# A change to a kernel

A Trainium2 kernel in raw Bass. Each change is traced through the code before it is run; then its result is given, and at the end why.

## The inputs

From the reference program:

~~~python
D_MODEL = 1024
BATCH = 1
SEQ = 256
DEPTH = 2
POOL_WINDOWS = (2, 4, 8, 16)
POOL_GROUP = 128
POOL_WIDTH = POOL_GROUP * len(POOL_WINDOWS)
ATTN_HEADS = 8
HEAD_DIM = 64
ATTN_WIDTH = ATTN_HEADS * HEAD_DIM
MOBA_BLOCK = 256
MOBA_TOPK = 3
Q_CHUNK = 64
RNN_BLOCKS = 10
RNN_BLOCK = 128
RNN_WIDTH = RNN_BLOCKS * RNN_BLOCK
RNN_CONV = 4
RG_C = 8.0
D_FF = 2816
FFN_CONV = 3
EPS = 1e-6
NEG_INF = -1e30
N_EVEN = (DEPTH + 1) // 2
N_ODD = DEPTH // 2
DEPTH_2 = 1
N_BRANCH = 4
D_MIX = D_MODEL // N_BRANCH
HEAD_A = 64
H_A = D_MIX // HEAD_A
LORA_W = 32
LORA_A = 32
LORA_V = 32
LORA_G = 64
LNX_EPS = 64e-5
CHUNK = 128
GROUP_B = 64
G_B = D_MIX // GROUP_B
CONV_K = 3
GROUP_D = 16
G_D = D_MIX // GROUP_D
N_STATE = 64
D_FF_2 = 4 * D_MODEL
LN_EPS = 1e-5
A_COLS = 3 * D_MIX + LORA_W + LORA_A + LORA_G
B_COLS = 2 * D_MIX
C_COLS = 3 * D_MIX
D_COLS = D_MIX
GATE_COLS = N_BRANCH * D_MODEL
OFF_B = A_COLS
OFF_C = OFF_B + B_COLS
OFF_D = OFF_C + C_COLS
OFF_G = OFF_D + D_COLS
def setup_inputs(seed=0):
    out = dict(first_inputs(seed))
    for name, value in second_inputs(seed + 1).items():
        if name != "x":
            out[name + "_2"] = value
    return out
def setup_inputs(seed=0):
    import zlib
    import numpy as np
    out = dict(_drawn_inputs(seed))
    spreads = {}
    factors = {'pa_q_gain': 5.107,
     'pa_k_gain': 5.546,
     'rg_conv_b': 2.992,
     'rg_b_a': 64.0,
     'rg_b_x': 47.717,
     'ffn_conv_b': 5.204,
     'rwkv_w2_2': 8.0,
     'rwkv_a0_2': 8.0,
     'rwkv_a2_2': 4.32,
     'rwkv_kk_2': 26.56,
     'rwkv_ka_2': 6.289,
     'rwkv_rk_2': 3.112,
     'rwkv_lnx_w_2': 8.0,
     'rwkv_lnx_b_2': 64.0,
     'sg_ln_w_2': 8.0,
     'sg_ln_b_2': 64.0,
     'sg_bs_2': 7.443,
     's5_a_re_2': 64.0,
     's5_a_im_2': 64.0,
     's5_b_re_2': 64.0,
     's5_b_im_2': 64.0,
     's5_c_re_2': 64.0,
     's5_c_im_2': 64.0,
     's5_log_dt_2': 64.0}
    for name, (base, spread) in spreads.items():
        noise = np.random.default_rng([zlib.crc32(name.encode()), seed]).standard_normal(out[name].shape)
        drawn = base * np.exp(spread * noise) if base else spread * noise
        out[name] = __import__('jax').numpy.asarray(drawn.astype(out[name].dtype))
    for name, factor in factors.items():
        out[name] = (out[name] * factor).astype(out[name].dtype)
    return out
~~~

## The kernel

This version passes the check below. Parts that the changes do not touch are left out, as marked.

~~~python
from contextlib import ExitStack
import concourse.bass as bass
import numpy as np
from concourse import mybir
F32 = mybir.dt.float32
F32R = mybir.dt.float32r
ALU = mybir.AluOpType
ACT = mybir.ActivationFunctionType
AX = mybir.AxisListType.X
MUL, ADD, SUB, MAX, MIN = ALU.mult, ALU.add, ALU.subtract, ALU.max, ALU.min
T = 256
TWO_PI = 6.283185307179586
ROUND = 12582912.0
VECS = [
    ("norm_mix0", 8), ("norm_mix1", 8), ("norm_ffn0", 8), ("norm_ffn1", 8), ("pool_scale", 4),
    ("q_gain", 1), ("k_gain", 1), ("rg_cw", 40), ("rg_cb", 10), ("rg_ba", 10), ("rg_bx", 10),
# ... lines 17 to 61 left out
    st = np.zeros((128, 4, 8))
    for j in range(4):
        st[:, j] = (2 * j + i // 64)[:, None] == np.arange(8)[None, :]
    c["cmask"] = st.reshape(128, 32)
    return [np.concatenate([np.asarray(c[n], np.float32) for n, _ in names], 1) for names in (CONSTS, CONSTS2)]
def split8(nk):
# ... lines 68 to 74 stand in the diff
    [("ffn_w_in0", 0), ("ffn_w_in0", 22), ("ffn_w_in0", 1)],
    [("rg_w_in", 10), ("rg_w_in", 11), ("rg_w_in", 12)],
    [("ffn_w_in1", 0), ("ffn_w_in1", 22), ("ffn_w_in1", 1)],
# ... lines 78 to 84 stand in the diff
    3, ("V",), ("S", 6), ("P", 5), ("T", 4), 2, ("O", 0), ("S", 7), ("P", 6), ("T", 5), ("A",), 1, ("O", 1), ("P", 7), ("T", 6),
    ("A",), 0, ("T", 7), ("O", 2), ("G", 3), ("A",), ("G", 2), ("A",), ("O", 3), ("G", 1), ("A",), ("G", 0), ("A",),
]
def weight_order():
    o = []
    def whole(w, nk, ms):
        for m in ms:
# ... lines 92 to 106 left out
    for l in range(2):
# ... lines 108 to 113 left out
        if l == 0:
            for n in range(2):
                for m in range(10):
                    whole("rg_w_in", 8, (m + 10 - 10 * n,))
                    if m in ADA_RG[n]:
# ... lines 119 to 143 left out
class Signal:
# ... lines 145 to 148 left out
    def up(self, key, by=1):
        self.n += by
        self.at[key] = self.n
        return self.sem, by
    def alias(self, key):
        self.at[key] = self.n
    def wait_ge(self, e, key=None):
        if not Signal.dry:
            v, k = self.n if key is None else self.at[key], (id(e), id(self))
            if Signal.passed.get(k, 0) < v:
                Signal.passed[k] = v
                e.wait_ge(self.sem, v)
class Blank:
    def then_inc(self, *_):
        return self
# ... lines 164 to 167 left out
def build(nc, d, out):
    with ExitStack() as ctx:
        cnt = [0]
        def alloc(stack, name, shape, dt=F32):
            cnt[0] += 1
            return stack.enter_context(nc.sbuf_tensor(f"{name}_{cnt[0]}", shape, dt))
        def signal(name):
            return Signal(ctx.enter_context(nc.semaphore("s_" + name)))
        ps = [ctx.enter_context(nc.psum_tensor(f"ps{i}", [128, 512], F32)) for i in range(8)]
# ... lines 177 to 198 left out
        cf = alloc(ctx, "cf", [128, 8, 10])
# ... lines 200 to 231 left out
        gate = alloc(st, "gate", [128, 10, T])
        xr = alloc(st, "xr", [128, 10, T])
        rr = alloc(st, "rr", [128, 10, T])
        ii = alloc(st, "ii", [128, 10, T])
        yh = alloc(st, "yh", [128, 10, T], F32R)
        yl = alloc(st, "yl", [128, 10, T], F32R)
        wab = alloc(st, "wab", [128, 20, 128])
        xl = alloc(st, "xl", [128, 3, T])
        sc = alloc(st, "sc", [128, 4, T])
# ... lines 241 to 304 left out
        def P(name, i=0, n=1):
            return vec[:, VOFF[name] + i:VOFF[name] + i + n]
# ... lines 307 to 310 left out
        cfr = [cf[:, n, :] for n in range(8)]
# ... lines 312 to 326 left out
        gslot, turns, before, held = {}, 0, {}, [None] * 3
# ... lines 328 to 340 left out
        high, low, through = signal("high"), signal("low"), signal("through")
        square, sum_v, sum_g, stat = signal("square"), signal("sum_dve"), signal("sum_pool"), signal("stat")
        mean, root, scaled, hhigh, hlow = (signal(n) for n in ("mean", "root", "scaled", "hhigh", "hlow"))
# ... lines 344 to 348 left out
        rg_pe, rg_act, rg_dve, rg_pool = signal("rg_pe"), signal("rg_act"), signal("rg_dve"), signal("rg_pool")
# ... lines 350 to 355 left out
        where = {}
# ... lines 357 to 369 left out
        def tensor_program(e):
# ... lines 371 to 373 left out
            def mm(o, l, r, start=True, stop=True):
                return e.matmul(o, l, r, start=start, stop=stop)
            def take(key):
                while spin[0] % 8 in held:
                    spin[0] += 1
                b = spin[0] % 8
                spin[0] += 1
                if b in freed:
                    s, ev = freed.pop(b)
                    s.wait_ge(e, ev)
                held.add(b)
                where[key] = b
                return ps[b]
            def give(key, s, ev):
                b = where[key]
                held.discard(b)
                freed[b] = s, ev
# ... lines 391 to 405 left out
            def project(w, ms, n):
                linear(w, ms, lambda k: (hh[:, k, 0:T], hl[:, k, 0:T]), 8, lambda k: hlow.wait_ge(e, (n, "scaled", k)))
# ... lines 408 to 425 left out
            def stats(n):
# ... lines 427 to 429 left out
                square.wait_ge(e, (n, 7))
# ... lines 431 to 458 left out
            def mod_turn():
                r, ada["late"] = ada["late"], None
                if r is not None:
                    p = take(("mod", r))
                    ada_act.wait_ge(e, r)
                    for q in range(4):
                        t = e.transpose(p[:, q * 128:q * 128 + 128], mrow[:, q * 128:q * 128 + 128], ident)
                    t.then_inc(*ada_pe.up(r))
                    give(("mod", r), ada_dve, ("mod", r))
            def pool_attn():
# ... lines 469 to 478 left out
                def row_stats():
# ... lines 480 to 482 left out
                    square.wait_ge(e, (0, 7))
# ... lines 484 to 502 left out
                def spread(g):
                    p = take(("b", g))
# ... lines 505 to 510 left out
                def values():
                    for z in range(2):
                        p = take(("vt", z))
# ... lines 514 to 518 left out
                def pool_out(g):
                    p = take(("po", g))
# ... lines 521 to 524 left out
                def scores(hd):
                    j, r = hd // 2, 64 * (hd % 2)
                    p = take(("s", hd))
# ... lines 528 to 533 left out
                def turn_p(hd):
                    p = take(("t", hd))
# ... lines 536 to 540 left out
                def values_of(j):
                    p = take(("o", j))
# ... lines 543 to 557 left out
                def also(m):
                    if m == 2:
                        mod_turn()
                residual(1, "pa_w_out", 8, pair(pah, pal), lambda k: at_dve.wait_ge(e, ("pal", k)), also, (4, 5, 6, 3, 2, 7, 1, 0))
            def conv_ffn(l):
# ... lines 563 to 569 left out
                give((w, 2), ff_dve, (l, "u", 2))
                for m in range(2, 22):
                    if m > 2:
                        project(w, [m], n)
                        give((w, m), ff_dve, (l, "u", m))
                    project(w, [m + 22], n)
# ... lines 576 to 593 stand in the diff
                for m in range(3, 10):
                    if m == 3:
                        project("rg_w_in", [13, 14], 2)
                    elif m > 4:
                        project("rg_w_in", [m + 10], 2)
                    give(("rg_w_in", m + 10), rg_dve, ("x", m))
                    for i in RI[m]:
                        ri(i)
                    if m in ADA_RG[0]:
# ... lines 603 to 610 stand in the diff
                        ri(i)
                outs = [take(("rg_w_out", m)) for m in range(8)]
                at = [(k, m) for k in range(8) for m in range(8)] + [(k, m) for m in range(8) for k in (8, 9)]
                for k, m in at:
                    c = number["rg_w_out", 0, k]
                    j = turn[c] % NS
                    low.wait_ge(e, c)
                    rg_dve.wait_ge(e, ("yl", k))
                    o, a, z = outs[m][:, 0:T], whi[j][:, m, :], wlo[c % NR][:, m, :]
                    mm(o, a, yh[:, k, :], k == 0, False)
                    mm(o, a, yl[:, k, :], False, False)
                    t = mm(o, z, yh[:, k, :], False, k == 9)
                    if k == 9:
                        t.then_inc(*rg_pe.up(("out", m)))
# ... lines 625 to 627 left out
            def y_of(m, n):
                c = number["yw", m, YW[n][0]]
                p = take(("yw", m, n))
# ... lines 631 to 637 left out
            def mixers():
# ... lines 639 to 653 left out
                def merge(m, n):
                    c = 19 + 8 * n + m
                    project("w_in", [c], 4)
                    give(("w_in", c), mx_act, ("gate", m, n))
                    if n:
                        y_of(m, n)
                def sg():
                    p = take("sg_mean")
# ... lines 662 to 667 left out
                    p = take("sg_var")
# ... lines 669 to 674 left out
                    p = take("sg_turn")
# ... lines 676 to 682 left out
                    for j in range(2):
                        p = take(("sg_mix", j))
# ... lines 685 to 892 left out
        def scalar_program(e):
            split = [0]
            ada = [0]
            def act(o, i, func, scale=1.0, bias=0.0, acc=None):
                return e.activation(o, i, func, bias=bias, scale=scale, accum_out=acc)
# ... lines 898 to 911 left out
            def out_of(w, m, nk=8):
                through.wait_ge(e, tail(w, m, nk))
                return ps[where[w, m]][:, 0:T]
# ... lines 915 to 930 left out
            def high_of_h(n, m):
                last_h = {1: ("pa_w_in", 0), 2: ("ffn_w_in0", 43), 3: ("rg_w_in", 9), 4: ("ffn_w_in1", 43), 5: ("w_in", 26)}
                if n and m == 0:
                    through.wait_ge(e, tail(*last_h[n]))
                    if n > 3:
                        ada_dve.wait_ge(e, "gsc")
                        sh = mod[:, 24 * (n - 4):24 * (n - 4) + 8].unsqueeze(2).to_broadcast([128, 8, 2])
                        act(hh[:, :, T:T + 2], sh, ACT.Copy).then_inc(*hhigh.up((n, "shift")))
                act(hh[:, m, 0:T], x[:, m, :], ACT.Copy, gain(n, m)).then_inc(*hhigh.up((n, m)))
            def h_tiles(n):
                stats(n)
                for k in range(8):
# ... lines 943 to 951 left out
                    act(hh[:, k, 0:T], r, ACT.Copy).then_inc(*hhigh.up((n, "scaled", k)))
# ... lines 953 to 964 left out
            def mod_step():
# ... lines 966 to 970 left out
                if k == 7:
# ... lines 972 to 974 left out
                    act(mrow[:, :], ps[where["ada", r]][:, :], ACT.Copy).then_inc(*ada_act.up(r))
            def s5_params():
                dt, mag, ph = cpar[0], cpar[2], cpar[3]
                act(dt, P("s_ldt", 0, 8), ACT.Exp).then_inc(*par_act.up("dt"))
                par_dve.wait_ge(e, "mag")
                act(mag, mag, ACT.Exp).then_inc(*par_act.up("mag"))
# ... lines 981 to 999 left out
            def pool_attn():
# ... lines 1001 to 1003 left out
                def column(c):
                    feed(tail("pa_w_in", c))
                    if 3 < c < 12:
# ... lines 1007 to 1009 left out
                        act(sq[:, a, :], out_of("pa_w_in", c), ACT.Square).then_inc(*at_act.up(("sq", c)))
                        at_dve.wait_ge(e, "gq")
                        act(qk[:, c - 4, :], out_of("pa_w_in", c), ACT.Copy, gq[:, :] if c < 8 else P("k_gain")).then_inc(*at_act.up(("qk", c - 4)))
                    elif c > 11:
                        act(vf[:, c - 12, :], out_of("pa_w_in", c), ACT.Copy).then_inc(*at_act.up(("v", c - 12)))
                    if c == 8:
                        stats(0)
                        at_dve.wait_ge(e, "var")
                        act(tk[:, 1, :], tk[:, 0, :], ACT.Sqrt).then_inc(*at_act.up("root"))
                def sums(g):
                    at_dve.wait_ge(e, ("hm", g))
                    act(iv[:, g, :], iv[:, g, :], ACT.Sqrt).then_inc(*at_act.up(("hr", g)))
                    if g == 0:
                        act(cpar[15], P("c", 0, 8), ACT.Sigmoid).then_inc(*ada_act.up("sig"))
                def spread(g):
# ... lines 1025 to 1027 left out
                    for z in range(2):
                        i = iv[:, g, z * 8:z * 8 + 8].rearrange("p (j s) -> p j s", j=2)[:, :, 2:4].unsqueeze(3).to_broadcast([128, 2, 2, 64])
                        t = act(ivk[:, z, :, :].rearrange("p j (s d) -> p j s d", s=2), i, ACT.Copy)
                    t.then_inc(*at_act.up(("ivk", g)))
                def values():
                    for z in range(2):
                        at_dve.wait_ge(e, "tk")
                        at_pe.wait_ge(e, ("vt", z))
                        act(vt[:, z, :], ps[where["vt", z]][:, :], ACT.Copy, tk[:, 1, 2 * z:2 * z + 1]).then_inc(*at_act.up(("vt", z)))
                def scores(hd):
                    s = sm[:, hd, :]
                    at_dve.wait_ge(e, ("max", hd))
                    act(L[:, hd, 0:128], L[:, hd, 0:128], ACT.Exp, bias=s[:, 0:1], acc=s[:, 2:3])
                    act(L[:, hd, 128:384], L[:, hd, 128:384], ACT.Exp, bias=s[:, 1:2], acc=s[:, 3:4]).then_inc(*at_act.up(("exp", hd)))
                def turn_p(hd):
                    at_pe.wait_ge(e, ("t", hd))
                    act(PT[:, hd, :], ps[where["t", hd]][:, 0:384], ACT.Copy).then_inc(*at_act.up(("PT", hd)))
                def pool_out(g):
                    at_pe.wait_ge(e, ("po", g))
                    act(pah[:, g, :], ps[where["po", g]][:, 0:T], ACT.Copy, P("pool_scale", g)).then_inc(*at_act.up(("pah", g)))
                def values_of(j):
                    at_pe.wait_ge(e, ("o", j))
                    act(pah[:, 4 + j, :], ps[where["o", j]][:, 0:T], ACT.Copy).then_inc(*at_act.up(("pah", 4 + j)))
# ... lines 1051 to 1057 left out
            def conv_ffn(l):
# ... lines 1059 to 1066 left out
                def behind(m):
                    if m >= 2:
                        k = m - 2
                        ff_dve.wait_ge(e, (l, "mul", k))
                        act(hidh[l][:, k, :], zg_[:, k % 3, :], ACT.Copy).then_inc(*ff_act.up((l, "hi", k)))
                    if 1 <= m <= 22:
# ... lines 1073 to 1075 left out
                        act(z, z, ACT.Gelu_apprx_tanh).then_inc(*ff_act.up((l, "gelu", k)))
                for m in range(22):
# ... lines 1078 to 1080 left out
                    else:
                        feed(tail(w, m))
                        last_tap(zu_, "u", m, out_of(w, m), m)
# ... lines 1084 to 1086 left out
                    else:
                        feed(tail(w, m + 22))
                        last_tap(zg_, "g", m + 22, out_of(w, m + 22), m)
# ... lines 1090 to 1094 left out
                def also(m):
                    next(steps, None)
                    if l == 0 and m == 3:
                        rg_dve.wait_ge(e, "c1")
                        act(cfr[1], cfr[1], ACT.Exp).then_inc(*rg_act.up("c1"))
                residual(2 * l + 2, f"ffn_w_out{l}", 22, also)
            def rglru():
                stat.wait_ge(e, 2)
                e.dma_start(wab[:, :, :], d["rg_wab"]).then_inc(*wab_in.up("all", 16))
                h_tiles(2)
                def last_tap(m):
                    if m < 3:
# ... lines 1107 to 1140 stand in the diff
                    for i in RI[m]:
# ... lines 1142 to 1162 stand in the diff
                            gather(3, m)
                            high_of_h(3, m)
                    feed(number["rg_w_out", 0, k])
                feed(first(3))
            def mixers():
# ... lines 1168 to 1174 left out
                def column(m):
                    feed(tail("w_in", m))
                    if m < 7:
                        o = lo_[:, :] if m == 6 else (fr, fk, fv)[m // 2][:, m % 2, :]
                        rw_dve.wait_ge(e, ("lift", m) if m in lifted else "omu")
                        act(o, lifted[m] if m in lifted else out_of("w_in", m), ACT.Copy, omu[:, m:m + 1]).then_inc(*rw_act.up(("mix", m)))
                    elif m < 11:
                        act((gu, gv)[(m - 7) // 2][:, (m - 7) % 2, :], out_of("w_in", m), ACT.Gelu_apprx_tanh).then_inc(*sg_act.up(("in", m - 7)))
                    elif m < 15:
                        act((cb, cc_)[(m - 11) // 2][:, (m - 11) % 2, :], out_of("w_in", m), ACT.Copy).then_inc(*sv_act.up(("in", m - 11)))
# ... lines 1185 to 1188 left out
                    else:
                        act(yd[:, m - 17, :], out_of("w_in", m), ACT.Copy).then_inc(*s5_act.up(("u", m - 17)))
                def merge(m, n):
                    c = 19 + 8 * n + m
                    feed(tail("w_in", c))
                    if n == 0:
                        s5_dve.wait_ge(e, ("turned back", m))
                        act(ga[:, m, :], out_of("w_in", c), ACT.Sigmoid).then_inc(*mx_act.up(("gate", m, 0)))
# ... lines 1197 to 1201 left out
                    act(gt[i], out_of("w_in", c), ACT.Sigmoid).then_inc(*mx_act.up(("gate", m, n)))
                    c = number["yw", m, YW[n][0]]
                    feed(c)
                    if n == 3:
# ... lines 1206 to 1208 left out
                        act(gt[j], ps[where["yw", m, n]][:, T:2 * T], ACT.Sigmoid).then_inc(*mx_act.up(("glu", m)))
                def gather_branches(m):
                    feed(number["yw", m, 0])
                    mx_dve.wait_ge(e, ("merged", m))
                    act(mgh[:, m, :], ga[:, m, :], ACT.Copy).then_inc(*mx_act.up(("mh", m)))
                def sg():
                    yield
                    sg_dve.wait_ge(e, "var")
                    act(me[:, 0, :], me[:, 0, :], ACT.Sqrt).then_inc(*sg_act.up("root"))
                    yield
                    sg_pe.wait_ge(e, "turn")
                    act(gvT[:, :, :], ps[where["sg_turn"]][:, :].rearrange("p (z c) -> p z c", z=2), ACT.Copy).then_inc(*sg_act.up("turn"))
                    yield
                    yield
                def s5():
                    for _ in range(9):
                        yield
                    for hf in range(2):
                        s5_dve.wait_ge(e, ("y", hf))
                        act(yd[:, hf, :], yd[:, hf, :], ACT.Gelu_apprx_tanh).then_inc(*s5_act.up("y"))
                    yield
                def rwkv():
                    rw_dve.wait_ge(e, ("shift", 6))
                    act(lo_[0:32, :], lo_[0:32, :], ACT.Tanh).then_inc(*rw_act.up("tanh"))
                    act(lo_[64:128, :], lo_[64:128, :], ACT.Sigmoid).then_inc(*rw_act.up("lg_in"))
                    yield
                    rw_pe.wait_ge(e, "lora")
                    for j in range(2):
                        o = slice(j * T, j * T + T)
                        act(ld[:, j, :], ps[where["lw"]][:, o], ACT.Sigmoid, bias=P("w0", j)).then_inc(*rw_act.up(("lw", j)))
                        act(aa[:, j, :], ps[where["la"]][:, o], ACT.Sigmoid, bias=P("a0", j)).then_inc(*rw_act.up(("la", j)))
                    rw_act.alias("lw")
                    rw_act.alias("la")
                    act(fg, ps[where["lg"]][:, 0:512].rearrange("p (j t) -> p j t", j=2), ACT.Copy).then_inc(*rw_act.up("lg"))
                    yield
                    rw_dve.wait_ge(e, "en")
                    act(en[:, :], en[:, :], ACT.Exp).then_inc(*rw_act.up("en"))
                    act(Rt[:, :, :], cs[:, :, :], ACT.Exp).then_inc(*rw_act.up("rt"))
                    rw_dve.wait_ge(e, "ld")
                    rw_act.wait_ge(e, "rt")
                    act(cs[:, :, :], cs[:, :, :], ACT.Exp, -1.0).then_inc(*rw_act.up("cs"))
                    act(ld, ld, ACT.Exp).then_inc(*rw_act.up("ld"))
# ... lines 1251 to 1253 left out
                    act(fe, ps[where["kk"]][:, 0:512].rearrange("p (j t) -> p j t", j=2), ACT.Sqrt).then_inc(*rw_act.up("kk"))
# ... lines 1255 to 1257 left out
                    for nm, dst in (("b", BT), ("k", KT), ("v", VT)):
                        rw_pe.wait_ge(e, ("T", nm))
                        act(dst[:, :, :], ps[where["T", nm]][:, 0:512].rearrange("p (z c) -> p z c", z=2), ACT.Copy).then_inc(*rw_act.up(("T", nm)))
# ... lines 1261 to 1263 left out
                    for lv in range(1, 6):
                        for z in range(2):
                            rw_pe.wait_ge(e, ("Q", lv, z))
                            act(Q[:, z, :, :], ps[where["Q", lv, z]][:, :].rearrange("p (h t) -> p h t", h=4), ACT.Copy).then_inc(*rw_act.up(("Q", lv, z)))
                        yield
                        yield
                    for z in range(2):
                        rw_pe.wait_ge(e, ("U0", z))
                        act(U0[:, z, :], ps[where["U0", z]][:, 0:256], ACT.Copy).then_inc(*rw_act.up(("U0", z)))
                    yield
                    for c in range(4):
# ... lines 1275 to 1278 left out
                        act(SA[rows, z, :], ps[where["SA", c]][rows, 0:256], ACT.Copy).then_inc(*rw_act.up(("SA", c)))
# ... lines 1280 to 1282 left out
                    for j in range(2):
                        rw_pe.wait_ge(e, ("o", j))
                        act(o_[:, j, :], ps[where["wkv", j]][:, 0:T], ACT.Copy).then_inc(*rw_act.up(("o", j)))
# ... lines 1286 to 1288 left out
                    act(fe, fe, ACT.Sqrt).then_inc(*rw_act.up("ln_root"))
# ... lines 1290 to 1302 left out
            def relu_ffn():
                stat.wait_ge(e, 5)
                h_tiles(5)
                def high_of(m):
                    ff_act.wait_ge(e, (2, "sq", m))
                    act(hid2h[:, m, :], zz[:, m % 4, :], ACT.Copy).then_inc(*ff_act.up((2, "hi", m)))
                for m in range(32):
                    feed(tail("ffn_w1", m))
                    r = zz[:, m % 4, :]
                    if m < 3:
                        ff_dve.wait_ge(e, (2, "lift", m))
                        act(r, r, ACT.Relu, bias=shw[:, m:m + 1]).then_inc(*ff_act.up((2, "relu", m)))
                    else:
                        if m > 3:
                            ff_dve.wait_ge(e, (2, "lo", m - 4))
                        act(r, out_of("ffn_w1", m), ACT.Relu).then_inc(*ff_act.up((2, "relu", m)))
# ... lines 1319 to 1326 left out
            act(dmy[:, :], dmy[:, :], ACT.Sqrt).then_inc(*at_act.up("dummy"))
# ... lines 1328 to 1352 left out
        def vector_program(e):
            split = [0]
            ada = {"n": 0, "late": None}
            def tt(o, a, b, op):
                return e.tensor_tensor(o, a, b, op)
            def ts(o, a, s1, s2, op0, op1=None):
                return e.tensor_scalar(o, a, s1, None, op0) if s2 is None else e.tensor_scalar(o, a, s1, s2, op0, op1)
            def stt(o, a, s, b, op0, op1):
                return e.scalar_tensor_tensor(out=o, in0=a, scalar=s, in1=b, op0=op0, op1=op1)
            def low_of(lo, src, hi):
                return tt(lo, src, hi.bitcast(F32), SUB)
# ... lines 1364 to 1375 left out
            def out_of(w, m, nk=8):
                through.wait_ge(e, tail(w, m, nk))
                return ps[where[w, m]][:, 0:T]
# ... lines 1379 to 1440 left out
            def mod_turn():
                r, ada["late"] = ada["late"], None
                if r is not None:
                    o = mod[:, 16 * r:16 * r + 16].rearrange("p (g q) -> p g q", q=4)
                    a_ = P("ada_b", 16 * r, 16).rearrange("p (g q) -> p g q", q=4)
                    ada_pe.wait_ge(e, r)
                    i_ = ps[where["mod", r]][:, :].rearrange("p (q g s) -> p g q s", g=4, s=32)[:, :, :, 0]
                    tt(o, i_, a_, ADD).then_inc(*ada_dve.up(("mod", r)))
# ... lines 1449 to 1453 left out
            def s5_params():
# ... lines 1455 to 1469 left out
                for v in (c1, c2, TWO_PI - c1 - c2):
                    par_dve.wait_ge(e)
                    stt(c[6], c[7], -v, c[6], MUL, ADD).then_inc(*par_dve.up(("off", v)))
# ... lines 1473 to 1515 left out
                for n in range(8):
# ... lines 1517 to 1524 left out
                    stt(a, C("iota"), c[14][:, n:n + 1], a, MUL, ADD).then_inc(*par_dve.up(("a", n)))
# ... lines 1526 to 1533 left out
            def pool_attn():
                ts(gq[:, :], P("q_gain"), 0.125, None, MUL).then_inc(*at_dve.up("gq"))
                def column(c):
                    feed(tail("pa_w_in", c))
                    if c < 4:
                        mean.wait_ge(e, ("rst", 0))
                        tt(u[:, c, 16:], out_of("pa_w_in", c), rst[:, :], MUL).then_inc(*at_dve.up(("u", c)))
                    if c == 8:
                        row_stats()
                def row_stats():
# ... lines 1544 to 1549 left out
                    root.wait_ge(e, 0)
                    e.reciprocal(rst[:, :], rst[:, :]).then_inc(*mean.up(("rst", 0)))
                    at_act.wait_ge(e, "root")
# ... lines 1553 to 1572 left out
                def scores(hd):
# ... lines 1574 to 1578 left out
                    stt(L[:, hd, 0:128], p[:, 0:128], iv[:, g, a:a + 1], dms[hd][:, 0:128], MUL, ADD)
                    stt(L[:, hd, 128:384], p[:, 128:384], iv[:, g, 8 + a:9 + a], dms[hd][:, 128:384], MUL, ADD).then_inc(*at_dve.up(("L", hd)))
# ... lines 1581 to 1590 left out
                def pool_out(g):
                    at_act.wait_ge(e, ("pah", g))
                    stt(pal[:, g, :], ps[where["po", g]][:, 0:T], P("pool_scale", g), pah[:, g, :].bitcast(F32), MUL, SUB).then_inc(*at_dve.up(("pal", g)))
                def values_of(j):
                    at_act.wait_ge(e, ("pah", 4 + j))
                    low_of(pal[:, 4 + j, :], ps[where["o", j]][:, 0:T], pah[:, 4 + j, :]).then_inc(*at_dve.up(("pal", 4 + j)))
# ... lines 1597 to 1602 left out
                def also(m):
                    next(steps, None)
                    if m == 2:
                        mod_turn()
                residual(1, "pa_w_out", 8, also)
            def decay():
                c = cfr
# ... lines 1610 to 1615 left out
                rg_act.wait_ge(e, "c1")
# ... lines 1617 to 1626 left out
                    rg_dve.wait_ge(e)
                    tt(c[3], c[3], c[2], MUL).then_inc(*rg_dve.up("c3"))
                    rg_dve.wait_ge(e)
                    ts(c[3], c[3], 1.0 / n, None, ADD).then_inc(*rg_dve.up("c3"))
                rg_dve.wait_ge(e)
                tt(c[3], c[3], c[1], MUL).then_inc(*rg_dve.up("c3"))
# ... lines 1633 to 1640 stand in the diff
            def conv_ffn(l):
                w = f"ffn_w_in{l}"
                zu_, zg_ = zu[l], zg[l]
                stat.wait_ge(e, 2 * l + 1)
                h_tiles(2 * l + 1)
                for i in range(3):
                    lift(zl[l][:, i, :], 2 * l + 1, i).then_inc(*ff_dve.up((l, "lift", i)))
                def taps(z, nm, m, src, slot):
                    ff_act.wait_ge(e, (l, nm, slot))
                    stt(z[:, slot % 3, 1:], src[:, 0:T - 1], P(f"ffn_cw{l}", 44 + m), z[:, slot % 3, 1:], MUL, ADD).then_inc(*ff_dve.up((l, nm, "mid", slot)))
                    ff_dve.wait_ge(e)
                    stt(z[:, slot % 3, 2:], src[:, 0:T - 2], P(f"ffn_cw{l}", m), z[:, slot % 3, 2:], MUL, ADD).then_inc(*ff_dve.up((l, nm, slot)))
                def behind(m):
                    if m >= 2:
                        k = m - 2
                        ff_act.wait_ge(e, (l, "hi", k))
                        low_of(hidl[l][:, k, :], zg_[:, k % 3, :], hidh[l][:, k, :]).then_inc(*ff_dve.up((l, "lo", k)))
                    if 1 <= m <= 22:
                        k = m - 1
                        z = zg_[:, k % 3, :]
                        ff_act.wait_ge(e, (l, "gelu", k))
                        tt(z, z, zu_[:, k % 3, :], MUL).then_inc(*ff_dve.up((l, "mul", k)))
                for m in range(22):
                    if m > 1:
                        feed(tail(w, m))
                    taps(zu_, "u", m, out_of(w, m) if m > 1 else zl[l][:, 2 * m, :], m)
                    if m:
                        feed(tail(w, m + 22))
                    taps(zg_, "g", m + 22, out_of(w, m + 22) if m else zl[l][:, 1, :], m)
# ... lines 1670 to 1675 stand in the diff
                    next(steps, None)
                    mod_turn()
                    if l == 0 and m in (2, 4):
                        next(decays)
                    if l == 1 and m == 0:
                        for n, nm in enumerate(("norm_mix2", "norm_ffn2")):
                            ada_dve.wait_ge(e)
                            stt(gsc[:, n, :], mod[:, 24 * n + 8:24 * n + 16], 1.0, P(nm, 0, 8), ADD, MUL).then_inc(*ada_dve.up("gsc"))
                residual(2 * l + 2, f"ffn_w_out{l}", 22, also)
            def rglru():
                stat.wait_ge(e, 2)
                def taps(m):
                    src = xl[:, m, :] if m < 3 else out_of("rg_w_in", m + 10)
                    rg_act.wait_ge(e, ("x", m))
                    for s in (1, 2, 3):
# ... lines 1691 to 1714 stand in the diff
                for m in range(3):
                    taps(m)
# ... lines 1717 to 1743 stand in the diff
                            add_to_x(3, m, ps[where["rg_w_out", m]][:, 0:T])
                            if m:
                                low_of_h(3, m - 1)
                        low_of_h(3, 7)
                    feed(number["rg_w_out", 0, k])
                feed(first(3))
            def mixers():
# ... lines 1751 to 1760 left out
                def column(m):
                    feed(tail("w_in", m))
                    if m < 7:
                        o = lo_[:, :] if m == 6 else (fr, fk, fv)[m // 2][:, m % 2, :]
                        p = lifted[m] if m in lifted else out_of("w_in", m)
                        rw_dve.wait_ge(e)
                        rw_act.wait_ge(e, ("mix", m))
                        stt(o[:, 1:], p[:, 0:T - 1], P("mu", m), o[:, 1:], MUL, ADD).then_inc(*rw_dve.up(("shift", m)))
                    elif 14 < m < 17:
                        j = m - 15
                        p = out_of("w_in", m)
# ... lines 1772 to 1775 left out
                        for s in (1, 2):
                            stt(y[:, s:], ci[:, 0:T - s], P("cw", (2 - s) * 2 + j), y[:, s:], MUL, ADD).then_inc(*sv_dve.up(("tap", j, s)))
                            sv_dve.wait_ge(e)
                        tt(y, y, cb[:, j, :], MUL).then_inc(*sv_dve.up("y"))
                def merge(m, n):
# ... lines 1781 to 1791 left out
                    mx_act.wait_ge(e, ("gate", m, n))
                    p = ps[where["yw", m, n]][:, 0:T]
                    if n == FIRST:
                        tt(pm[:, m, :], p, g, MUL).then_inc(*mx_dve.up(("prod", m, n)))
                        mx_dve.alias(("sum", m, n))
# ... lines 1797 to 1800 left out
                def gather_branches(m):
# ... lines 1802 to 1805 left out
                    mx_act.wait_ge(e, ("gate", m, 0))
# ... lines 1807 to 1809 left out
                    for k in {0: (), 7: (6, 7)}.get(m, (m - 1,)):
                        mx_act.wait_ge(e, ("mh", k))
                        low_of(mgl[:, k, :], ga[:, k, :], mgh[:, k, :]).then_inc(*mx_dve.up(("ml", k)))
                def sg():
# ... lines 1814 to 1824 left out
                    sg_act.wait_ge(e, "root")
                    e.reciprocal(me[:, 0, :], me[:, 0, :]).then_inc(*sg_dve.up("inv"))
                    sg_dve.wait_ge(e)
                    for j in range(2):
                        stt(gv[:, j, :], gv[:, j, :], P("sglw", j), me[:, 0, :], MUL, MUL).then_inc(*sg_dve.up(("norm", j)))
# ... lines 1830 to 1842 left out
                def s5():
# ... lines 1844 to 1861 left out
                    stt(cc[:, 1, :, :], cc[:, 1, :, :], -1.0, cd[:, 0, :, :], MUL, SUB).then_inc(*s5_dve.up("c"))
# ... lines 1863 to 1873 left out
                    for i in range(8):
# ... lines 1875 to 1895 left out
                        if i == 4:
                            s5_pe.wait_ge(e, ("y", 3))
                            stt(yd[:, 0, :], yd[:, 0, :], P("s_d", 0), ps[where["s5y", 0]][:, 0:T], MUL, ADD).then_inc(*s5_dve.up(("y", 0)))
                        yield
                    s5_pe.wait_ge(e, ("y", 7))
                    stt(yd[:, 1, :], yd[:, 1, :], P("s_d", 1), ps[where["s5y", 1]][:, 0:T], MUL, ADD).then_inc(*s5_dve.up(("y", 1)))
                    yield
                def rwkv():
# ... lines 1904 to 1916 left out
                    c4 = cs[:, :, :].rearrange("p j (c t) -> p (j c) t", t=64)
# ... lines 1918 to 2099 left out
                e.tensor_tensor(ii[:, m, :], ii[:, m, :], xr[:, m, :], MUL).then_inc(*rg_pool.up(("ix", m)))
# ... lines 2101 to 2153 left out
def lay(i):
# ... lines 2155 to 2180 left out
    o["rg_w_in"] = tiles(a["rg_w_in"][0])
# ... lines 2182 to 2196 left out
    sc = np.stack([a["s5_c_re_2"][0], a["s5_c_im_2"][0]]).reshape(2, 8, 2, 16, 64)
# ... lines 2198 to 2213 left out
~~~

## The check

Each version is built for the chip and then run in the instruction-level simulator with its race detector on. The run must end, and the outputs must be finite and agree with the reference within bounds. A version can fail by a data race, a semaphore race, a deadlock, NaN or inf, wrong values, a read of memory that it has not written, or a refusal by the build. The simulator fills memory that was never written with NaN and refuses most reads of bytes that still belong to an earlier tile. The race detector takes semaphore waits and drains, with what follows from them, as order. Queue order serves between TensorE's matmuls and transposes, except in the row-tile case below; on another engine it does not order a compute instruction's write after an earlier compute instruction's read, whatever the distance. It also counts as data races, when nothing orders them, two engines on one PSUM bank and 32-partition quadrant, reads included; two matmuls from different row tiles of one tiling mode into one bank and quadrant; and two Pool instructions in which different Q7 cores both read or both write the same 16 partitions, the cores being counted from each operand's start partition. A wait on an engine's compute instruction covers its earlier compute instructions. Most reads of SBUF or PSUM bytes last written under another tensor's name are refused, padding included.

## Change 1, to the kernel above

~~~diff
--- before.py
+++ after.py
@@ -68,7 +68,7 @@
     n = -(-nk // 8)
     return [nk // n + (i < nk % n) for i in range(n)]
 ADA_IN = ((), (2, 5, 8, 11, 14, 17, 19, 21))
-ADA_RG = ((5, 7, 9), (1, 3, 5, 7, 8))
+ADA_RG = ((5, 7, 9), (1, 3, 5, 7, 9))
 YW = ((0, 2), (2, 2), (4, 2), (6, 4))
 EARLY = [
     [("pa_w_in", 4)],
@@ -78,7 +78,8 @@
     [("w_in", 6), ("w_in", 2), ("w_in", 3)],
     [("ffn_w1", 0), ("ffn_w1", 1), ("ffn_w1", 2)],
 ]
-RI = ((), (), (), (), (), (), (0, 1), (2, 3), (4, 5), (6,), (7,), (8,), (9,)) + ((),) * 7
+RI = ((), (), (), (), (), (0, 1), (2,), (3, 4), (5,), (6, 7), (8, 9)) + ((),) * 9
+FOURS = ((0, 4), (4, 8), (8, 10))
 ATTN = [
     4, 8, 5, 9, 6, ("N", 0), 10, ("B", 0), 7, ("S", 0), 11, ("S", 1), ("P", 0), 12, ("N", 1), ("S", 2), ("P", 1), ("T", 0),
     13, ("B", 1), ("S", 3), ("P", 2), ("T", 1), ("A",), 14, ("S", 4), ("P", 3), ("T", 2), 15, ("S", 5), ("P", 4), ("T", 3), ("A",),
@@ -576,18 +577,19 @@
                     give((w, m + 22), ff_dve, (l, "g", m))
                     if m in ADA_IN[l]:
                         mod_step()
+                    if m == 4:
+                        mod_turn()
                 def also(m):
                     mod_turn()
                 residual(2 * l + 2, f"ffn_w_out{l}", 22, pair(hidh[l], hidl[l]), lambda k: ff_dve.wait_ge(e, (l, "lo", k)), also)
             def rglru():
                 def ri(m):
-                    p, p2 = take(("r", m)), take(("i", m))
+                    p = take(("ri", m))
                     wab_in.wait_ge(e, "all")
                     rg_dve.wait_ge(e, ("x", m))
-                    mm(p[:, 0:T], wab[:, m, :], xr[:, m, :]).then_inc(*rg_pe.up(("r", m)))
-                    mm(p2[:, 0:T], wab[:, 10 + m, :], xr[:, m, :]).then_inc(*rg_pe.up(("i", m)))
-                    give(("r", m), rg_act, ("r", m))
-                    give(("i", m), rg_act, ("i", m))
+                    mm(p[:, 0:T], wab[:, m, :], xr[:, m, :])
+                    mm(p[:, T:2 * T], wab[:, 10 + m, :], xr[:, m, :]).then_inc(*rg_pe.up(("i", m)))
+                    give(("ri", m), rg_act, ("i", m))
                 early(2)
                 for m in range(3):
                     give(("rg_w_in", m + 10), rg_dve, ("lift", m))
@@ -603,8 +605,7 @@
                         mod_step()
                 for m in range(10):
                     project("rg_w_in", [m], 2)
-                    give(("rg_w_in", m), rg_act, ("gate", m))
-                    mod_turn()
+                    give(("rg_w_in", m), rg_act, ("gate" if m < 5 else "gelu", m))
                     if m in ADA_RG[1]:
                         mod_step()
                     for i in RI[m + 10]:
@@ -1107,34 +1108,32 @@
                         rg_dve.wait_ge(e, ("lift", m))
                     act(xr[:, m, :], xl[:, m, :] if m < 3 else out_of("rg_w_in", m + 10), ACT.Identity, P("rg_cw", 30 + m), P("rg_cb", m)).then_inc(*rg_act.up(("x", m)))
                 def ri(m):
-                    rg_pe.wait_ge(e, ("r", m))
-                    act(rr[:, m, :], ps[where["r", m]][:, 0:T], ACT.Sigmoid, bias=P("rg_ba", m)).then_inc(*rg_act.up(("r", m)))
                     rg_pe.wait_ge(e, ("i", m))
-                    act(ii[:, m, :], ps[where["i", m]][:, 0:T], ACT.Sigmoid, bias=P("rg_bx", m)).then_inc(*rg_act.up(("i", m)))
+                    act(rr[:, m, :], ps[where["ri", m]][:, 0:T], ACT.Sigmoid, bias=P("rg_ba", m)).then_inc(*rg_act.up(("r", m)))
+                    act(ii[:, m, :], ps[where["ri", m]][:, T:2 * T], ACT.Sigmoid, bias=P("rg_bx", m)).then_inc(*rg_act.up(("i", m)))
                 for m in range(3):
                     last_tap(m)
-                def decays(ms):
-                    for m in ms:
-                        rg_pool.wait_ge(e, ("ix", m))
-                        rg_dve.wait_ge(e, "cf")
-                        act(xr[:, m, :], rr[:, m, :], ACT.Tanh, cfr[5][:, m:m + 1]).then_inc(*rg_act.up(("tanh", m)))
-                        if m > 3:
-                            rg_dve.wait_ge(e, ("size", m - 4))
-                        act(sc[:, m % 4, :], rr[:, m, :], ACT.Exp, cfr[6][:, m:m + 1]).then_inc(*rg_act.up(("square", m)))
-                        rg_act.wait_ge(e)
-                        act(rr[:, m, :], rr[:, m, :], ACT.Exp, cfr[4][:, m:m + 1]).then_inc(*rg_act.up(("decay", m)))
-                def roots(ms):
-                    for m in ms:
-                        rg_dve.wait_ge(e, ("size", m + 1))
-                        act(xr[:, m:m + 2, :], xr[:, m:m + 2, :], ACT.Sqrt).then_inc(*rg_act.up(("root", m)))
-                        rg_act.alias(("root", m + 1))
-                def gelus(ms):
-                    for m in ms:
-                        rg_act.wait_ge(e, ("gate", m))
-                        act(gate[:, m, :], gate[:, m, :], ACT.Gelu_apprx_tanh).then_inc(*rg_act.up(("gelu", m)))
+                def bends(g):
+                    a_, b_ = FOURS[g]
+                    rg_pool.wait_ge(e, ("ix", b_ - 1))
+                    rg_dve.wait_ge(e, ("decline", b_ - 1))
+                    act(xr[:, a_:b_, :], rr[:, a_:b_, :], ACT.Tanh).then_inc(*rg_act.up(("tanh", g)))
+                def decays(g):
+                    a_, b_ = FOURS[g]
+                    rg_act.wait_ge(e, ("tanh", g))
+                    act(rr[:, a_:b_, :], rr[:, a_:b_, :], ACT.Exp, -1.0).then_inc(*rg_act.up(("decay", g)))
+                def roots(g):
+                    a_, b_ = FOURS[g]
+                    rg_dve.wait_ge(e, ("size", g))
+                    act(xr[:, a_:b_, :], xr[:, a_:b_, :], ACT.Sqrt).then_inc(*rg_act.up(("root", g)))
+                def gelus():
+                    rg_act.wait_ge(e, ("gate", 4))
+                    act(gate[:, 0:5, :], gate[:, 0:5, :], ACT.Gelu_apprx_tanh).then_inc(*rg_act.up(("gelu", 0)))
+                    for m in range(1, 5):
+                        rg_act.alias(("gelu", m))
                 def high_of_y(m):
                     rg_dve.wait_ge(e, ("y", m))
-                    act(yh[:, m, :], gate[:, m, :], ACT.Copy).then_inc(*rg_act.up(("yh", m)))
+                    act(yh[:, m:m + 2, :], gate[:, m:m + 2, :], ACT.Copy).then_inc(*rg_act.up(("yh", m)))
                 for m in range(3, 10):
                     feed(tail("rg_w_in", m + 10))
                     last_tap(m)
@@ -1142,21 +1141,30 @@
                         ri(i)
                     if m in ADA_RG[0]:
                         mod_step()
+                bends(0)
                 for m in range(10):
                     feed(tail("rg_w_in", m))
-                    act(gate[:, m, :], out_of("rg_w_in", m), ACT.Copy).then_inc(*rg_act.up(("gate", m)))
+                    if m < 5:
+                        act(gate[:, m, :], out_of("rg_w_in", m), ACT.Copy).then_inc(*rg_act.up(("gate", m)))
+                    else:
+                        act(gate[:, m, :], out_of("rg_w_in", m), ACT.Gelu_apprx_tanh).then_inc(*rg_act.up(("gelu", m)))
                     if m in ADA_RG[1]:
                         mod_step()
                     for i in RI[m + 10]:
                         ri(i)
-                    decays({2: (0, 1, 2, 3), 3: (4, 5, 6), 4: (7, 8, 9)}.get(m, ()))
-                    roots({5: (0, 2), 6: (4, 6), 7: (8,)}.get(m, ()))
-                    gelus({7: (0, 1), 8: (2, 3, 4), 9: (5, 6, 7, 8, 9)}.get(m, ()))
-                    if m > 7:
-                        high_of_y(m - 8)
+                    if m < 2:
+                        bends(m + 1)
+                    for g in {1: (0, 1), 2: (2,)}.get(m, ()):
+                        decays(g)
+                    for g in {3: (0, 1), 4: (2,)}.get(m, ()):
+                        roots(g)
+                    if m == 5:
+                        gelus()
+                    if m > 6:
+                        high_of_y(2 * m - 14)
                 for k in range(10):
-                    if k < 8:
-                        high_of_y(k + 2)
+                    if k < 2:
+                        high_of_y(2 * k + 6)
                     if k == 9:
                         for m in range(8):
                             resid.wait_ge(e, (3, m))
@@ -1633,8 +1641,6 @@
                 rg_dve.wait_ge(e)
                 stt(c[3], c[3], 2.0, c[0], MUL, ADD).then_inc(*rg_dve.up("c3"))
                 rg_dve.wait_ge(e)
-                ts(c[4], c[3], -8.0, None, MUL).then_inc(*rg_dve.up("c4"))
-                ts(c[6], c[3], -16.0, None, MUL).then_inc(*rg_dve.up("c6"))
                 ts(c[5], c[3], 8.0, None, MUL).then_inc(*rg_dve.up("cf"))
                 yield
             decays = decay()
@@ -1670,6 +1676,8 @@
                     behind(m)
                     if m in ADA_IN[l]:
                         mod_step()
+                    if m == 6:
+                        mod_turn()
                 behind(22)
                 behind(23)
                 def also(m):
@@ -1691,24 +1699,35 @@
                         stt(xr[:, m, s:], src[:, 0:T - s], P("rg_cw", (3 - s) * 10 + m), xr[:, m, s:], MUL, ADD).then_inc(*rg_dve.up(("x", m, s)))
                         rg_dve.wait_ge(e)
                     rg_dve.alias(("x", m))
-                def sizes(ms):
-                    for m in ms:
-                        rg_act.wait_ge(e, ("square", m))
-                        stt(xr[:, m, :], sc[:, m % 4, :], 1.0, xr[:, m, :], ADD, MUL).then_inc(*rg_dve.up(("size", m)))
+                def decline(m):
+                    rg_act.wait_ge(e, ("r", m))
+                    rg_dve.wait_ge(e, "cf")
+                    ts(rr[:, m, :], rr[:, m, :], cfr[5][:, m:m + 1], None, MUL).then_inc(*rg_dve.up(("decline", m)))
+                def size(g):
+                    a_, b_ = FOURS[g]
+                    s_ = sc[:, 0:b_ - a_, :]
+                    rg_act.wait_ge(e, ("decay", g))
+                    if g:
+                        rg_dve.wait_ge(e, ("size", g - 1))
+                    tt(s_, rr[:, a_:b_, :], rr[:, a_:b_, :], MUL).then_inc(*rg_dve.up(("square", g)))
+                    rg_dve.wait_ge(e)
+                    stt(xr[:, a_:b_, :], s_, 1.0, xr[:, a_:b_, :], ADD, MUL).then_inc(*rg_dve.up(("size", g)))
+                def inputs(g):
+                    a_, b_ = FOURS[g]
+                    rg_pool.wait_ge(e, ("ix", b_ - 1))
+                    rg_act.wait_ge(e, ("root", g))
+                    tt(ii[:, a_:b_, :], ii[:, a_:b_, :], xr[:, a_:b_, :], MUL).then_inc(*rg_dve.up(("b", g)))
                 def scan(m):
-                    rg_act.wait_ge(e, ("root", m))
-                    rg_pool.wait_ge(e, ("ix", m))
-                    tt(ii[:, m, :], ii[:, m, :], xr[:, m, :], MUL).then_inc(*rg_dve.up(("b", m)))
-                    rg_dve.wait_ge(e)
-                    rg_act.wait_ge(e, ("decay", m))
+                    rg_dve.wait_ge(e, ("b", m // 4))
                     e.tensor_tensor_scan(xr[:, m, :], rr[:, m, :], ii[:, m, :], 0.0, MUL, ADD).then_inc(*rg_dve.up(("scan", m)))
                 def times_gate(m):
-                    rg_act.wait_ge(e, ("gelu", m))
-                    rg_dve.wait_ge(e)
-                    tt(gate[:, m, :], gate[:, m, :], xr[:, m, :], MUL).then_inc(*rg_dve.up(("y", m)))
+                    rg_act.wait_ge(e, ("gelu", m + 1))
+                    rg_dve.wait_ge(e, ("scan", m + 1))
+                    tt(gate[:, m:m + 2, :], gate[:, m:m + 2, :], xr[:, m:m + 2, :], MUL).then_inc(*rg_dve.up(("y", m)))
                 def low_of_y(m):
                     rg_act.wait_ge(e, ("yh", m))
-                    low_of(yl[:, m, :], gate[:, m, :], yh[:, m, :]).then_inc(*rg_dve.up(("yl", m)))
+                    low_of(yl[:, m:m + 2, :], gate[:, m:m + 2, :], yh[:, m:m + 2, :]).then_inc(*rg_dve.up(("yl", m)))
+                    rg_dve.alias(("yl", m + 1))
                 h_tiles(2)
                 for m in range(3):
                     lift(xl[:, m, :], 2, m).then_inc(*rg_dve.up(("lift", m)))
@@ -1717,27 +1736,32 @@
                 for m in range(3, 10):
                     feed(tail("rg_w_in", m + 10))
                     taps(m)
+                    for i in RI[m - 1]:
+                        decline(i)
                     if m in ADA_RG[0]:
                         mod_step()
                 for m in range(10):
                     feed(tail("rg_w_in", m))
-                    mod_turn()
+                    for i in RI[m + 9]:
+                        decline(i)
                     if m in ADA_RG[1]:
                         mod_step()
-                    sizes({2: (0, 1), 3: (2, 3, 4), 4: (5, 6, 7), 5: (8, 9)}.get(m, ()))
-                    for i in {6: (0, 1), 7: (2,), 8: (3,), 9: (4,)}.get(m, ()):
-                        scan(i)
+                    for g in {2: (0, 1), 3: (2,)}.get(m, ()):
+                        size(g)
+                    if m in (4, 5, 7):
+                        inputs({4: 0, 5: 1, 7: 2}[m])
+                    if 4 <= m < 9:
+                        scan(2 * m - 8)
+                        scan(2 * m - 7)
+                    if m > 5:
+                        times_gate(2 * m - 12)
                     if m > 7:
-                        times_gate(m - 8)
-                    if m == 9:
-                        low_of_y(0)
+                        low_of_y(2 * m - 16)
                 for k in range(10):
-                    if k < 5:
-                        scan(k + 5)
-                    if k < 8:
-                        times_gate(k + 2)
-                    if k < 9:
-                        low_of_y(k + 1)
+                    if k == 0:
+                        times_gate(8)
+                    if k < 3:
+                        low_of_y(2 * k + 4)
                     if k == 9:
                         for m in range(8):
                             rg_pe.wait_ge(e, ("out", m))
~~~

### Trace

1. The hunks, in order.
 - `ADA_RG[1]`: the last step moves from m=8 to m=9.
 - `RI` gets a new layout; `FOURS` is new, three groups of lanes.
 - Tensor `conv_ffn`: `mod_turn()` at m == 4.
 - Tensor `ri`: one bank, columns 0:T and T:2T, one increment `("i", m)`.
 - Tensor gate loop: release key "gate" or "gelu"; `mod_turn` removed.
 - Scalar `rglru`: `ri` on the joint bank; `bends`, `decays`, `roots`, `gelus`, `high_of_y` work on groups of `rr`, `xr`, `gate`, `yh`.
 - Vector `decay`: c4 and c6 removed.
 - Vector `conv_ffn`: `mod_turn` at m == 6.
 - Vector `rglru`: `decline`, `size`, `inputs`, paired `times_gate` and `low_of_y`, a new schedule.

2. ADA count. `ADA_RG` has 3 + 5 = 8 entries before and after, and `if k == 7` closes a row. Row 1 now closes at gate step m=9. `weight_order` tests `m in ADA_RG[n]` with the same tuple, so the order of weights follows. Tensor runs this step before `outs = [take(...) for m in range(8)]`, which needs every bank unheld. Would a held `("mod", 1)` bank break it? No: that bank is now taken only in `conv_ffn(1)`. The release of the ada bank lies in unseen lines of `mod_step`; the step still ends before `outs`.

3. The moved turn. For l=0, `late` was consumed by the attention's `also(2)`, and `ADA_IN[0]` is empty, so the m == 4 and m == 6 calls do nothing. For l=1, tensor at m=4 has run only one step of row 2 (m=2), so `late` is still 1. Vector at m=6 has run two (m=2, 5), also far from eight. `mrow` is next written at m=21. Can the bank's release deadlock? Vector reaches `mod_turn` after the tap of g at m=6, so tensor must issue u and g for m=5 and 6, four takes. With the ada bank held, six others rotate before the mod bank comes again. No cycle. Row 1 of `mod` is needed at `gsc` in `also(0)` at the earliest printed use, later than m=6.

4. `RI`. Index 5:(0,1), 6:(2), 7:(3,4), 8:(5), 9:(6,7), 10:(8,9), then 9 empty: length 20. `RI[m + 10]` reaches 19, `RI[m + 9]` 18. Every lane 0 to 9 appears once. Vector declines through `RI[m - 1]`: 0,1 at m=6; 2 at 7; 3,4 at 8; 5 at 9; then 6,7 at gate 0 and 8,9 at gate 1. All ten covered.

5. The joint bank. Two `start=True` matmuls write columns 0:256 and 256:512, 2 KiB, one bank. Does the second destroy the first? The Trainium skill's PSUM page says that `first_mm` clears bits, not data, and neither half accumulates further. Both matmuls precede the increment in tensor order; scalar waits for `("i", m)`, then reads both halves, and the bank is released on the second read. No concurrent bank access.

6. `rr` and `xr` through the bends. `decline(m)` waits `("r", m)` and "cf", which is still written as c5 = 8·c3. `bends(g)` waits pool `("ix", b_-1)` and `("decline", b_-1)`, then overwrites `xr`. Earlier readers of `xr`: Pool is waited for, tensor's `ri` was waited for by scalar's own `ri`, vector's taps precede the decline. For g=0 the lanes end at 3; for g=2 at 9, whose `ri` ran at gate 0. `decays` waits its own `("tanh", g)` before writing `rr`, which orders write after read.

7. `size`. g=0: waits `("decay", 0)`, writes `sc[:, 0:4]`, waits for itself, reads it into `xr`. g=1 waits `("size", 0)` before overwriting `sc`. g=2 uses two lanes. The arithmetic: tanh(8cr)·(exp(-8cr)² + 1), the same quantity as exp(-16cr) earlier. The tanh write is covered, since scalar's decay comes after it.

8. Cross waits, by step. Scalar 0: `bends(1)` waits vector 0's decline 7, issued after vector's own feed, while scalar's feed for step 0 is already done. Scalar 1: `bends(2)` waits vector 1, then decays 0 and 1. Vector 2: sizes 0, 1 need scalar 1. Scalar 3: roots 0, 1 need vector 2. Vector 3: size 2 needs scalar 2. Scalar 4: root 2 needs vector 3. Vector 4, 5, 7: inputs 0, 1, 2 need scalar 3, 3, 4. The edges always go to an earlier point; no cycle.

9. Scans. Steps 4 to 8 run pairs 0,1 up to 8,9. `("b", m // 4)` gives 0, 1, 2; lane 8 needs `inputs(2)`, which runs at m=7. That wait orders the overwrite of `xr` after the read in `inputs`, and the root wait covers the decay in `rr`.

10. The gelu keys. `("gelu", 5)` is signalled at scalar 5 before the batch for 0 to 4, so it carries the smaller value. `times_gate(4)` waits `("gelu", 5)`; does that leave lane 4 unordered? `times_gate(0)` at vector 6 already waited for `("gelu", 1)`, aliased to the batch, so lane 4 is covered. The batch itself waits `("gate", 4)`. Bank release for m<5 uses "gate", for m≥5 "gelu", both signalled.

11. The y pairs. `times_gate` 0, 2, 4, 6 at m=6 to 9, 8 at k=0; each scan pair ends earlier. `high_of_y` 0, 2, 4 at scalar 7 to 9, then 6, 8 at k=0, 1: y 6 is from vector 9, y 8 from vector k=0. `low_of_y` 0, 2 at 8, 9, then 4, 6, 8 at k=0 to 2, each after its yh. Odd `yl` keys are aliased. Tensor's `yh` reads follow from `yl`. Lanes are ready no later relative to the feeds than before: 0 to 3 by m=9 against 0.

12. Removed names: `("square", m)`, per-lane `("root")`, `("tanh")`, tensor `("r", m)`. Printed waits on them are gone too; Pool's waits around the product of `ii` and `xr` are left out and `("i", m)` persists.

13. Forecast: no fault found. The riskiest access is lane 4 in `times_gate(4)`, closed by the earlier wait on `("gelu", 1)`; next is the overwrite of `xr` in `bends`, closed by the `("ix", b_ - 1)` and `("decline", b_ - 1)` waits. The remaining risk is in unseen feed and `mod_step` lines.

Verdict before the run: it passes the check (chance of passing: 86 in 100).

### Result

The version passed the check. It also gave the right result on a Trainium2 chip.

## Why change 1 passed

A near version failed with a data race:

~~~text
PsumBankConflict: PSUM bank conflict (core 0): Activation READ(ps0) and the earlier PE WRITE(ps0) both use PSUM bank 0, partitions 0-31, and nothing orders them: the earlier instruction is PE instruction #2454 and engine Activation is only synchronized with PE instructions through #2453.
Prior Instruction I-8776 :  PE Matmult out=[dt.float32@ps0_set+256:[[512, 128], [1, 256]]] in=[dt.float32@xr_71_set:[[2560, 128], [1, 256]], dt.float32@wab_76_set+1280:[[2560, 128], [1, 128]]] start_tensor_calc=True stop_tensor_calc=True tile_size=(128, 128) tile_position=(0, 0)  update:S[s_rg_pe]++1
[cut]
~~~

From that version to this one:

~~~diff
--- before.py
+++ after.py
@@ -588,5 +588,5 @@
                     wab_in.wait_ge(e, "all")
                     rg_dve.wait_ge(e, ("x", m))
-                    mm(p[:, 0:T], wab[:, m, :], xr[:, m, :]).then_inc(*rg_pe.up(("r", m)))
+                    mm(p[:, 0:T], wab[:, m, :], xr[:, m, :])
                     mm(p[:, T:2 * T], wab[:, 10 + m, :], xr[:, m, :]).then_inc(*rg_pe.up(("i", m)))
                     give(("ri", m), rg_act, ("i", m))
@@ -1109,7 +1109,6 @@
                     act(xr[:, m, :], xl[:, m, :] if m < 3 else out_of("rg_w_in", m + 10), ACT.Identity, P("rg_cw", 30 + m), P("rg_cb", m)).then_inc(*rg_act.up(("x", m)))
                 def ri(m):
-                    rg_pe.wait_ge(e, ("r", m))
+                    rg_pe.wait_ge(e, ("i", m))
                     act(rr[:, m, :], ps[where["ri", m]][:, 0:T], ACT.Sigmoid, bias=P("rg_ba", m)).then_inc(*rg_act.up(("r", m)))
-                    rg_pe.wait_ge(e, ("i", m))
                     act(ii[:, m, :], ps[where["ri", m]][:, T:2 * T], ACT.Sigmoid, bias=P("rg_bx", m)).then_inc(*rg_act.up(("i", m)))
                 for m in range(3):
@@ -1709,4 +1708,6 @@
                     s_ = sc[:, 0:b_ - a_, :]
                     rg_act.wait_ge(e, ("decay", g))
+                    if g:
+                        rg_dve.wait_ge(e, ("size", g - 1))
                     tt(s_, rr[:, a_:b_, :], rr[:, a_:b_, :], MUL).then_inc(*rg_dve.up(("square", g)))
                     rg_dve.wait_ge(e)
~~~

The place most likely to break is the shared bank in tensor `ri`: one matmul writes columns 0:256 and a second writes 256:512 of the same bank, while scalar reads both halves. What keeps it right is that the only increment, `("i", m)`, hangs on the second matmul, and scalar does `rg_pe.wait_ge(e, ("i", m))` before either read. A wait on an engine's compute instruction covers its earlier compute instructions, so both writes are ordered.

The near version incremented `("r", m)` on the first matmul and let scalar read 0:T after it. Its message names the pair's writer: PE #2454, output `ps0_set+256`, operands `xr` at offset 0 and `wab_76_set+1280` (10 × 128), so the second matmul of lane 0. Activation was ordered only through #2453, evidently the first matmul.

The rule comes from the check and message, and the PSUM page agrees: a TensorE write and a ScalarE read on one bank and quadrant collide, disjoint columns included. The two zero regions coincide, but `first_mm` clears bits, not data, and nothing accumulates afterwards. This version passed on the chip; the near version on a chip is not run.

The trace in hindsight. The forecast was right. Step 5 covers the pair in the near version's message: both matmuls precede the increment that scalar waits for.

Step 3 is false in "Row 1 of `mod` is needed at `gsc`". A row r fills columns 16r to 16r+15, so row 1 is 16:32. The `gsc` lines read `24 * n + 8` onward, 8:16 and 32:40, rows 0 and 2. The earliest printed read in row 1 is 24:32, the shift in `high_of_h` for n=5. The moved turn is still early enough.

Step 2 left the ada bank's release to unseen lines, and step 12 left Pool's waits there; the pass settles both for the simulator. Step 13 ranked lane 4 in `times_gate(4)` riskiest, though the near run broke at the bank of step 5.

To carry over. When two matmuls are packed into one PSUM bank for another engine to read, check that the reader's first read is ordered after the last matmul into that bank and quadrant, as by a wait on it or on a later matmul; disjoint columns do not separate them.
